# A change to a kernel

A Trainium2 kernel in raw Bass. Each change is traced through the code before it is run; then its result is given, and at the end why.

## The inputs

From the reference program:

~~~python
D_MODEL = 1024
BATCH = 1
SEQ = 512
DEPTH = 2
N_MIXERS = 2
EPS = 1e-6
NEG_INF = -1e30
HG_HEADS = 8
HG_DK = 128
HG_DV = D_MODEL // HG_HEADS
HG_CHUNK = 64
NSA_HEADS = 16
NSA_KV = 4
NSA_GROUP = NSA_HEADS // NSA_KV
NSA_HD = D_MODEL // NSA_HEADS
CMP_LEN = 32
CMP_STRIDE = 16
SEL_LEN = 64
SEL_TOPK = 16
WINDOW = 512
Q_BLOCK = 32
FORCED_SCORE = 1e4
D_FF = 2816
CONV_W = 3
DEPTH_2 = 1
D_MIX = D_MODEL
ATT_WIDTH = D_MIX // 2
POOL_WIDTH = D_MIX - ATT_WIDTH
HEAD_DIM = 64
N_HEADS = ATT_WIDTH // HEAD_DIM
IDX_HEADS = 4
IDX_DIM = 64
IDX_ROPE_DIM = 32
INDEX_TOPK = 256
POOL_WINDOWS = (2, 4, 8, 16)
N_POOL_GROUPS = len(POOL_WINDOWS)
POOL_CH = POOL_WIDTH // N_POOL_GROUPS
ROPE_THETA = 10000.0
NORM_EPS = 1e-6
Q_BLOCK_2 = 128
IN_SPLITS = (ATT_WIDTH, ATT_WIDTH, ATT_WIDTH, IDX_HEADS * IDX_DIM, IDX_DIM, IDX_HEADS, POOL_WIDTH)
IN_COLS = sum(IN_SPLITS)
_drawn_inputs = setup_inputs
def setup_inputs(seed=0):
    out = dict(first_inputs(seed))
    for name, value in second_inputs(seed + 1).items():
        if name != "x":
            out[name + "_2"] = value
    return out
def setup_inputs(seed=0):
    import zlib
    import numpy as np
    out = dict(_drawn_inputs(seed))
    spreads = {}
    factors = {'norm_mix': 4.153,
     'norm_ffn': 4.608,
     'hg_gnorm': 6.855,
     'nsa_cmp_pe': 4.018,
     'ffn_conv_b': 6.146,
     'ffn1_norm_2': 4.722,
     'mix_norm_2': 4.058,
     'q_norm_2': 8.0,
     'k_norm_2': 8.0,
     'ffn2_norm_2': 7.487,
     'pool_scale_2': 2.713}
    for name, (base, spread) in spreads.items():
        noise = np.random.default_rng([zlib.crc32(name.encode()), seed]).standard_normal(out[name].shape)
        drawn = base * np.exp(spread * noise) if base else spread * noise
        out[name] = __import__('jax').numpy.asarray(drawn.astype(out[name].dtype))
    for name, factor in factors.items():
        out[name] = (out[name] * factor).astype(out[name].dtype)
    return out
~~~

## The kernel

This version passes the check below. Parts that the changes do not touch are left out, as marked.

~~~python
import numpy as np
import concourse.bass as bass
import concourse.mybir as mybir
F32 = mybir.dt.float32
F32R = mybir.dt.float32r
I32 = mybir.dt.int32
ALU = mybir.AluOpType
ACT = mybir.ActivationFunctionType
AX = mybir.AxisListType
P = 128
S = 512
D = 1024
KD = D // P
TT = S // P
# ... lines 15 to 20 left out
FIRST = 5
UP_GROUPS = KF // 2
LN_EXP = 6
LINE = 256
def constants():
    p = np.arange(P)[:, None]
    cols, at = [], {}
    def put(name, a):
        a = np.asarray(a, np.float32).reshape(P, -1)
        at[name] = (sum(c.shape[1] for c in cols), a.shape[1])
# ... lines 31 to 34 left out
    for m in range(5):
        hs = 1 << m
        own = (p // (2 * hs) == f // (2 * hs)) & (p // hs % 2 == 0) & (f // hs % 2 == 1)
# ... lines 38 to 41 left out
    tok = (np.arange(TT)[None, :, None] * P + p[:, :, None])
# ... lines 43 to 45 left out
    for tag, half in (("", 32), ("_i", 16)):
# ... lines 47 to 58 left out
    def up(self, key, by=1):
        self.n += by
        assert (self.name, key) not in self.found, (self.name, key)
        self.found[self.name, key] = self.n
        return self.sem, by
    def more(self, key, by=16):
# ... lines 65 to 67 left out
    def at(self, key):
        if not self.table:
            return self.sem, 1
        return self.sem, self.table[self.name, key]
# ... lines 72 to 74 left out
    def wait_ge(self, sem, value):
        if self.passed.get(sem.name, 0) < value:
            self.e.wait_ge(sem, value)
            self.passed[sem.name] = value
# ... lines 79 to 99 left out
class Kernel:
# ... lines 101 to 125 left out
    def memory(self):
# ... lines 127 to 144 left out
        self.ps = nc.alloc_psum_tensor("ps", [P, 8, S], F32)
# ... lines 146 to 150 left out
        self.rows = sb("vec_rows", [P, 4, P], at=ar + 16384)
# ... lines 152 to 154 left out
        at = ar + 81920 + 5 * 512
# ... lines 156 to 163 left out
        self.nq = sb("nsa_q", [P, 16, S], F32R, at=ar)
        self.nk = sb("nsa_k", [P, 8, S], F32R, at=ar + 32768)
        self.nk_lo = sb("nsa_k_lo", [P, 8, S], F32R, at=self.m_at + 12288)
# ... lines 167 to 172 left out
        at = [self.m_at]
# ... lines 174 to 218 left out
        place = {n: ar + 45056 + 8192 * j for j, n in enumerate(("t1", "t2", "t3", "t4"))}
# ... lines 220 to 253 left out
        io, at, used = self.io, {}, [0] * 4
# ... lines 255 to 272 left out
        self.units, self.loads, self.load_at, self.slot, self.slot_before, self.raw_before = [], [], {}, [], [], []
# ... lines 274 to 276 left out
        def load(key, pieces, slot=None):
# ... lines 278 to 291 left out
        def one(pieces, width=512):
# ... lines 293 to 358 left out
    def moving(self, feature, kt):
        if feature.startswith("t"):
            return self.feat[feature][:, kt, 0, :], self.feat[feature][:, kt, 1, :]
        kt, tok = kt + 4 * (feature[1] == "2"), slice(256 * (feature[2] == "2"), 256 * (feature[2] == "2") + 256)
# ... lines 363 to 379 left out
MOD_BESIDE = [(0, 2, 0), (0, 3, 1), (0, 4, 2), (0, 5, 3), (1, 0, 0), (1, 1, 0), (1, 2, 1), (1, 3, 2), (1, 4, 3), (1, 5, 4)]
POOL_SQUARES = ("hg", "ffn_a", "nsa")
HALVES = (1, 0)
# ... lines 383 to 411 left out
OUT_PAIRS = {"hg": (0, 1, 2, 3), "nsa": (0, 1, 2, 3), "dsa": (2, 3, 0, 1)}
DSA_GROUPS = (("index", 1536, 324), ("k", 512, 512), ("q", 0, 512), ("u", 1860, 512), ("v", 1024, 512))
INDEX, KEYS, QUERIES, POOLED, VALUES = range(5)
# ... lines 415 to 436 left out
        key, slot, pieces = K.loads[n]
# ... lines 438 to 463 left out
    for half in halves_of("ffn_d"):
# ... lines 465 to 484 left out
    tensor_norm_rest(K, "nsa", 5)
# ... lines 486 to 515 left out
    for part in range(2):
# ... lines 517 to 521 left out
        ins = K.nc.tensor.matmul(K.ps[:, bank, n:n + 1], K.m_acc[:, slot, n * P:(n + 1) * P], K.ones[:, 0:1], start=True, stop=True)
# ... lines 523 to 525 left out
    for half in range(2):
        for slot in range(4):
# ... lines 528 to 533 left out
        ins = K.nc.tensor.transpose(K.ps[:, bank + n // 4, n % 4 * P:(n % 4 + 1) * P], K.mod_rows[:, n * P:(n + 1) * P], K.ident)
# ... lines 535 to 550 left out
        bank, total = (4 if tag == "ffn_c" else 0) + n, K.plain_sum[s]
        K.pe.wait_ge(*K["squares_by_vector"].at((s, 7)))
        K.pe.wait_ge(*K["x_new"].at((tag, norm_order(tag)[5])))
        ins = K.nc.tensor.matmul(K.ps[:, bank, :], K.ones, total[:, :], start=True, stop=True)
# ... lines 555 to 558 left out
def tensor_unit_products(K, tag, u, items, done=None, midway=None):
    n = 0
    for at, (out, lhsT, rhs, start, stop) in enumerate(items):
        if midway and 2 * at == len(items):
            midway()
        ins = K.nc.tensor.matmul(out, lhsT, rhs, start=start, stop=stop)
# ... lines 565 to 574 left out
def feature_items(K, u, banks, moving=None, count=KD, by_bank=False, first=0):
# ... lines 576 to 584 left out
def token_items(K, u, banks, width, by_bank=False, features=None, count=KD):
# ... lines 586 to 589 left out
    for kk, t in sorted(order, key=lambda o: o[1]) if by_bank else order:
        kt, w = 2 * u[1] + kk, slice(kk * 512, kk * 512 + width)
        out, tok = K.ps[:, banks[t], 0:width], slice(t * P, (t + 1) * P)
# ... lines 593 to 595 left out
def hid_items(K, u, n, banks, by_token, by_bank=False):
    items, pair = [], n % UP_GROUPS
    hi, lo, hid_hi, hid_lo = K.hi(u), K.lo(u), K.ring_hi[n % 2], K.ring_lo[n % 2]
    order = [(kk, t) for kk in range(2) for t in range(4)]
    for kk, t in sorted(order, key=lambda o: o[1]) if by_bank else order:
        out, opens, ends = K.ps[:, banks[t], :], pair == kk == 0, pair == UP_GROUPS - 1 and kk == 1
        if by_token:
            w, tok = slice(kk * 512, kk * 512 + 512), slice(t * P, (t + 1) * P)
# ... lines 604 to 610 left out
def tensor_first_unit(K, h_tag, u0, banks, width=None):
# ... lines 612 to 630 left out
def tensor_group(K, h_tag, u0, banks, width=None, beside=None, tag=None, midway=None, first=False):
# ... lines 632 to 640 left out
        at = (u0 + u, pairs[u])
# ... lines 642 to 672 left out
    at, banks, before = K.unit["hg", n, gi] + u, range(4, 8), beside_levels(i - 1) if i else ("q", 1, 3)
# ... lines 674 to 678 left out
        ins = K.nc.tensor.matmul(out, lhsT, rhs, start=start, stop=stop)
# ... lines 680 to 690 left out
def tensor_hgrn_mix(K):
    nc, pe = K.nc, K.pe
    def scores(m, h):
        n = level_number(m, h)
        q, _, k = hgrn_tiles(K, h)
        if m < 0:
            evac_wait(K, pe, ("hg", "q", n % 4))
            evac_wait(K, pe, ("hg", "q", h))
            pe.wait_ge(*K["small_vec"].at(("k", h)))
        else:
            pe.wait_ge(*K["hg_key"].at(made_with(h, max(m, 1))))
            if m:
                pe.wait_ge(*K["hg_query"].at(made_with(h, m)))
        if m == 6:
            pe.wait_ge(*placed(K, level_number(5, 4 + h) if h < 2 else n - 2))
        elif n >= 4:
            pe.wait_ge(*placed(K, n - 4))
        for c in range(TT):
            first, second = slice(c * P, c * P + 64), slice(c * P + 64, (c + 1) * P)
            if m == 6:
                ins = nc.tensor.matmul(K.ps[0:64, level_bank(m, h), second], k[:, first], q[:, second], start=True, stop=True)
            elif m == 5:
                s, t = c * P, c * P + 64
                nc.tensor.matmul(K.ps[0:32, level_bank(m, h), s + 32:s + 64], k[:, s:s + 32], q[:, s + 32:s + 64], start=True, stop=True)
                ins = nc.tensor.matmul(K.ps[64:96, level_bank(m, h), t + 32:t + 64], k[:, t:t + 32], q[:, t + 32:t + 64], start=True, stop=True)
            else:
                nc.tensor.matmul(K.ps[0:64, level_bank(m, h), first], k[:, first], q[:, first], start=True, stop=True)
                ins = nc.tensor.matmul(K.ps[64:P, level_bank(m, h), second], k[:, second], q[:, second], start=True, stop=True)
        ins.then_inc(*K["hg_scores"].up(n))
# ... lines 720 to 744 left out
    def output(h):
# ... lines 746 to 752 left out
        else:
            pe.wait_ge(*K["squared"].at(("head", h - 2)))
# ... lines 755 to 761 left out
    def square_sum(h):
        pe.wait_ge(*K["squared"].at(("head", h)))
# ... lines 764 to 782 left out
        for after, fn in ((2, turn), (3, carry), (5, square_sum), (4, output)):
# ... lines 784 to 789 left out
    two = slice(2 * p, 2 * p + 2)
# ... lines 791 to 794 left out
    tile, at = K.decay_at[m] if m else (K.proj[:, 8:16, :].rearrange("p h t -> p (h t)"), 0)
# ... lines 796 to 809 left out
def tensor_out_unit(K, tag, i, u):
    gi, pair = HALVES[i], OUT_PAIRS[tag][u]
    at = K.unit[tag + "_out", gi] + u
    K.pe.wait_ge(*K["h_low"].at((tag + "_out", 2 * pair + 1)))
# ... lines 814 to 816 left out
MOD_AMID = {"ffn_a": (1, 0), "ffn_b": (5, 4)}
MODS_IN_SECOND_HALF = {2: 2, 4: 3, 8: 4}
def tensor_ffn(K, tag):
    pe = K.pe
    before = PLAIN_BEFORE.get(tag)
# ... lines 822 to 838 left out
        tensor_group(K, tag, K.unit[tag, g], up_banks(tag, g), beside=beside if before and g == 0 else None,
                     first=g == 0 and not before)
    if tag in FAST:
        tensor_fast_up(K, tag, emptied)
    for h, half in enumerate(halves_of(tag)):
# ... lines 844 to 847 left out
        for pair in range(UP_GROUPS):
            u, final = K.unit[tag, "down"] + h * UP_GROUPS + pair, pair == UP_GROUPS - 1
            pe.wait_ge(*K["hid_low"].at((tag, h * UP_GROUPS + pair) if tag in FAST else (tag, pair, 1)))
# ... lines 851 to 865 left out
            if tag in MOD_AMID and h == 0 and pair == 8:
                part, slot = MOD_AMID[tag]
                emptied(UP_GROUPS - 1)
                pe.wait_ge(*K["mod_unit_added"].at((1, part, KD - 1)))
                tensor_mod_columns(K, (1, part), slot, 0)
            if tag == "ffn_a" and h and pair in MODS_IN_SECOND_HALF:
                part = MODS_IN_SECOND_HALF[pair]
                pe.wait_ge(*K["x_new"].at((tag, norm_order(tag)[3])))
                pe.wait_ge(*K["mod_unit_added"].at((1, part, KD - 1)))
                tensor_mod_columns(K, (1, part), part - 1, part + 3)
            if h and 1 <= pair < 5:
                if tag == "ffn_d":
                    tensor_store(K, pair - 1, halves_of(tag)[0])
# ... lines 879 to 881 left out
        before = PLAIN_BEFORE[tag]
# ... lines 883 to 888 left out
    before = {"ffn_a": "hg", "ffn_b": "nsa"}[tag]
# ... lines 890 to 900 left out
    pe, ps = K.pe, K.ps
    for g, product in fast_order():
        u, (_, feature, role) = K.unit[tag, g, product], PRODUCTS[product]
        bank, opens = fast_bank(tag, g, role), product in OPENING
# ... lines 905 to 971 left out
        if u < 2:
            hidden(u)
SLOTS = ((3,), (2, 0), (1,))
SLOT_OF = {3: 0, 2: 1, 0: 1, 1: 2}
IN_SLOT = {3: 0, 2: 0, 0: 384, 1: 0}
ROW_AT = {3: 0, 2: 512, 0: 896, 1: 1024}
KEY_AT = {0: 0, 1: 512, 3: 896, 2: 1024}
UNITS = 32
def unit_of(u):
# ... lines 981 to 986 stand in the diff
HEADS = 8
def dsa_kept(K, e, u, bank):
# ... lines 989 to 1004 stand in the diff
        if u:
            kept(u - 1, bank)
        for n, (t, k) in enumerate(tiles):
            at = ROW_AT[t] + k * P
            ins = nc.tensor.transpose(K.ps[:, bank, n * P:(n + 1) * P], K.n_p[u % 3][:, at:at + P], K.ident)
        ins.then_inc(*K["nsa_turned"].up((u, bank)))
    def kept(u, bank):
        pe.wait_ge(*K["nsa_kept_vec" if bank == 5 else "nsa_kept_act"].at((u, bank)))
    def values(v, tiles):
        p, br = v // 2, v % 2
        i = p // 2
        if br == 0 and tiles[0] == 0 and p:
            pe.wait_ge(*K["h_low"].at(("nsa_out", p - 1)))
        for k in tiles:
            kept(2 * v + 1, {0: 4, 1: 5, 3: 5, 2: 6}[k])
            w = (TT - k) * P
            for u in (2 * v, 2 * v + 1):
                ins = nc.tensor.matmul(K.ps[own_rows(u), OUT_BANK, k * P:S], K.nv[:, k, 64 * i + 256 * br:64 * i + 256 * br + 64],
                                       K.n_pT[u % 2][:, KEY_AT[k]:KEY_AT[k] + w], start=br == 0 and k == 0, stop=False)
# ... lines 1024 to 1036 left out
    def compressed_keys():
# ... lines 1038 to 1040 left out
        for rows in (slice(0, 64), slice(64, P)):
            ins = nc.tensor.matmul(K.ps[rows, 6, 0:128], K.w2[0:64, :], hs[0:64, :, :], start=True, stop=True)
# ... lines 1043 to 1047 left out
    def compressed(i, step):
        if step == 0:
# ... lines 1050 to 1052 left out
            for j in range(4):
                head, cols = 4 * i + j, slice(96 - 32 * j, 224 - 32 * j)
                nc.tensor.matmul(K.ps[:, 7, :], K.kc[:, i, cols], K.nq[:, head, :], start=j == 0, stop=False)
                ins = nc.tensor.matmul(K.ps[:, 7, :], K.kc_lo[:, i, cols], K.nq[:, head, :], start=False, stop=j == 3)
# ... lines 1057 to 1061 left out
            ins.then_inc(*K["c_scores"].up(i))
        elif step == 5:
            pe.wait_ge(*K["c_scaled"].at(i))
            for t in range(TT):
                ins = nc.tensor.transpose(K.ps[:, 7, t * P:(t + 1) * P], K.spc[:, t * P:(t + 1) * P], K.ident)
            ins.then_inc(*K["c_turned"].up(i))
    nsa_evac(K, pe, 2)
    nsa_evac(K, pe, 4)
    pe.wait_ge(*K["key_twice"].at((3, 1, 1)))
# ... lines 1071 to 1078 stand in the diff
            tensor_stay_busy(K, 4, 6)
            turn_gates()
        if n == UNITS + 2:
            tensor_out_unit(K, "nsa", 0, 0)
        if n == 0:
            compressed_keys()
        if v is not None:
            values(v, (0, 1, 3, 2))
            if v % 2:
# ... lines 1088 to 1105 left out
        tensor_out_unit(K, "nsa", 0, u)
    K.pe.wait_ge(*K["h_low"].at(("nsa_out", KD - 1)))
    for u in range(4):
        tensor_out_unit(K, "nsa", 1, u)
def dsa_evac(K, e, gi, n):
    e.wait_ge(*K["act_evac"].at(("dsa", gi, n)))
def tensor_dsa_in(K):
    nc, pe = K.nc, K.pe
    def index_heads():
        for n, (cols, rows) in enumerate(((slice(0, P), P), (slice(P, 2 * P), P), (slice(2 * P, 2 * P + 64), 64))):
            dsa_evac(K, pe, INDEX, n)
            pe.wait_ge(*K["rotated_v"].at("i"))
            for t in range(TT):
                ins = nc.tensor.transpose(K.ps[0:rows, n, t * P:(t + 1) * P], K.ti[:, t, cols], K.ident)
            ins.then_inc(*K["index_heads"].up(n))
    def index_scores(t):
# ... lines 1122 to 1125 left out
        for h in range(4):
            rows = own_rows(h)
            if t < 3:
                pe.wait_ge(*K["relu"].at((t + 1, h)))
            nc.tensor.matmul(K.ps[:, h, 0:w], K.iT[rows, h // 2, t * P:(t + 1) * P], K.iT[rows, 2, 0:w], start=True, stop=True) \
# ... lines 1131 to 1170 left out
def tensor_dsa_mix(K):
    nc, pe = K.nc, K.pe
    def scores(u, slot):
        rows, p = own_rows(u), u // 2
        if u:
            pe.wait_ge(*K["dsa_max"].at((u - 1, SLOTS[slot][-1])))
        else:
            dsa_evac(K, pe, VALUES, SCORE_BANKS[slot])
        for t in SLOTS[slot]:
            w, tok = (t + 1) * P, slice(t * P, (t + 1) * P)
            out = K.ps[:, score_bank(t), IN_SLOT[t]:IN_SLOT[t] + w]
            nc.tensor.matmul(out, K.dq_hi[rows, p, tok], K.dk_hi[rows, p, 0:w], start=True, stop=False)
            nc.tensor.matmul(out, K.dq_lo[rows, p, tok], K.dk_hi[rows, p, 0:w], start=False, stop=False)
            nc.tensor.matmul(out, K.dq_hi[rows, p, tok], K.dk_lo[rows, p, 0:w], start=False, stop=True) \
                .then_inc(*K["dsa_scores"].up((u, t)))
    def turn(u, bank):
        tiles = {4: [(t, 0) for t in range(4)], 5: [(1, 1), (2, 1), (3, 1), (3, 3)], 6: [(2, 2), (3, 2)]}[bank]
# ... lines 1188 to 1254 left out
        ins = K.nc.tensor.transpose(K.ps[:, n, j * P:(j + 1) * P], K.xT[:, half * 4 + j, t * P:(t + 1) * P], K.ident)
# ... lines 1256 to 1280 left out
    if fast is not None and fast[2] in ADDED:
        act.wait_ge(*K["pool_sum"].at((*fast[:2], PRODUCTS[fast[2]][0])))
    elif fast is not None and fast[2] in WEIGHTS_IN:
# ... lines 1284 to 1290 left out
def scalar_start(K):
    nc, act = K.nc, K.act
    nc.scalar.dma_start(K.const[:, :], K.io["const"]).then_inc(*K.first_rows_landed.more("all"))
    for tile, first, n, src in K.vec_at.values():
        if tile == 0:
            nc.scalar.dma_start(K.rows[first:first + n, tile, :], src).then_inc(*K.first_rows_landed.more("all"))
# ... lines 1297 to 1299 left out
    for kt in range(KD):
        act.wait_ge(*K["x_turned"].at(kt))
        nc.scalar.activation(K.xT[:, kt, :], K.ps[:, kt % 4, :], ACT.Copy).then_inc(*K["x_in"].up(kt))
# ... lines 1303 to 1323 left out
def scalar_rstd(K, tag):
    act, rstd = K.act, K.scratch[tag][2]
    act.wait_ge(*K["x_squares_summed"].at((tag, norm_order(tag)[-1])))
    K.nc.scalar.activation(rstd[:, :], K.ps[:, norm_bank(tag), :], ACT.Ln, bias=K.eps, scale=1.0 / D).then_inc(*K["rstd"].up((tag, "ln")))
    act.wait_ge(*K["rstd"].at((tag, "ln")))
    K.nc.scalar.activation(rstd[:, :], rstd[:, :], ACT.Exp, scale=-0.5).then_inc(*K["rstd"].up(tag))
def scalar_norm_apply(K, tag, h_tag, bias, need=None):
# ... lines 1331 to 1336 left out
        K.nc.scalar.activation(hi, t, ACT.Identity, bias=bias(kt)).then_inc(*K["h_high"].up((h_tag, kt)))
# ... lines 1338 to 1341 left out
def scalar_norm(K, tag, h_tag, bias, need=None):
# ... lines 1343 to 1353 left out
def scalar_plain_square(K, tag, n):
    kt = norm_order(tag)[n]
    K.act.wait_ge(*K["x_new"].at((tag, kt)))
    for s in PLAIN_SUMS[tag]:
# ... lines 1358 to 1361 left out
        K.nc.scalar.activation(K.plain_sq[s][n % 2][:, :], K.xT[:, kt, :], ACT.Square,
                               scale=K.v["final_norm"][:, kt:kt + 1] if s == "final" else 1.0).then_inc(*K["squared"].up((s, n)))
def scalar_plain_rstd(K, tag):
    nc, act, (s, *second) = K.nc, K.act, PLAIN_SUMS[tag]
    r, bank = (K.rstd_first if second else K.rstd_of[tag])[:, :], 4 if tag == "ffn_c" else 0
    scalar_ln_exp(K)
    act.wait_ge(*K["x_squares_summed"].at((s, "all")))
    ins = nc.scalar.activation(r, K.ps[:, bank, :], ACT.Ln, bias=K.eps, scale=1.0 / D)
    if tag == "ffn_c":
        ins = nc.scalar.activation(K.token_rstd, K.ps[:, bank + 1, 0:TT], ACT.Ln, bias=K.eps, scale=1.0 / D)
    ins.then_inc(*K["rstd"].up((tag, "ln")))
    act.wait_ge(*K["rstd"].at((tag, "ln")))
    ins = nc.scalar.activation(r, r, ACT.Exp, scale=-0.5)
    if tag == "ffn_c":
        ins = nc.scalar.activation(K.token_rstd, K.token_rstd, ACT.Exp, scale=-0.5)
    ins.then_inc(*K["rstd"].up(tag))
    if second:
        r = K.rstd_of[tag][:, :]
        act.wait_ge(*K["final_step"].at("squares"))
        nc.scalar.activation(r, r, ACT.Ln, bias=K.eps, scale=1.0 / D).then_inc(*K["rstd"].up(("final", "ln")))
        act.wait_ge(*K["rstd"].at(("final", "ln")))
        nc.scalar.activation(r, r, ACT.Exp, scale=-0.5).then_inc(*K["rstd"].up("final"))
def scalar_hgrn_in(K):
    nc, act = K.nc, K.act
    F, GT = KD, 3 * KD
    for i, n in enumerate("fq"):
        for gi in range(2):
# ... lines 1389 to 1394 left out
            for j in range(4):
                b, kt = 4 * gi + j, 4 * gi + j
                src = K.ps[:, b, :]
                if n == "f":
                    nc.scalar.activation(K.hg_kk[:, kt, :], src, ACT.Sigmoid, scale=-1.0).then_inc(*K["small_act"].up(("k", kt)))
# ... lines 1400 to 1406 left out
    for u in range(4):
        if u == 3:
            for j in (0, 2):
                summed_beside(K, act, "q", 1, j)
                nc.scalar.activation(K.proj[:, 4 + j, :], K.ps[:, 4 + j, :], ACT.Copy).then_inc(*K["act_evac"].up(("hg", "q", 4 + j)))
# ... lines 1412 to 1414 left out
def scalar_hgrn_mix(K):
    nc, act = K.nc, K.act
    def place(m, h):
        n, hs = level_number(m, h), 1 << m
        act.wait_ge(*K["hg_scores"].at(n))
        act.wait_ge(*placed(K, level_number(4, h)))
        for r in range(0, P, 2 * hs):
            rows, cols = slice(r, r + hs), slice(r + hs, r + 2 * hs)
            ins = nc.scalar.activation(chunks(K.hg_scT[:, h, :])[rows, :, cols], chunks(K.ps[:, level_bank(m, h), :])[rows, :, cols], ACT.Copy)
        ins.then_inc(*K["hg_placed_act"].up(n))
    def keep_turned(h):
# ... lines 1426 to 1428 left out
        nc.scalar.activation(K.hg_kdT[h % 2][:, :], K.ps[:, 4 + h % 2, :], ACT.Copy).then_inc(*K["hg_turned_kept"].up(h))
    def square(h):
        act.wait_ge(*K["hg_out"].at(h))
        nc.scalar.activation(hgrn_tiles(K, h)[2], K.ps[:, 2 + h % 2, :], ACT.Square).then_inc(*K["squared"].up(("head", h)))
    def rstd(h):
# ... lines 1434 to 1436 left out
        nc.scalar.activation(r, K.ps[:, 7, :], ACT.Ln, bias=K.eps, scale=1.0 / P).then_inc(*K["head_rstd"].up((h, "ln")))
        act.wait_ge(*K["head_rstd"].at((h, "ln")))
        nc.scalar.activation(r, r, ACT.Exp, scale=-0.5).then_inc(*K["head_rstd"].up(h))
    def high(h):
        act.wait_ge(*K["gated_g"].at(h))
        nc.scalar.activation(K.h_hi[:, h, :], hgrn_tiles(K, h)[0], ACT.Copy).then_inc(*K["h_high"].up(("hg_out", h)))
# ... lines 1443 to 1452 left out
        tiles = range(4) if n == "g" else (0, 2)
# ... lines 1454 to 1468 left out
        for after, fn in ((2, keep_turned), (5, rstd), (4, square), (6, high)):
# ... lines 1470 to 1503 left out
    K.nc.scalar.add_instruction(mybir.InstLoadActFuncSet(name=K.nc.get_next_instruction_name(), act_func_set_id=LN_EXP, ins=[], outs=[]))
# ... lines 1505 to 1508 left out
def scalar_features(K, tag, u):
    before = PLAIN_BEFORE.get(tag)
# ... lines 1511 to 1515 left out
    if u >= 4:
        name = ("t1", "t3", "t2", "t4")[u - 4]
        K.act.wait_ge(*K["feature_made"].at((tag, name)))
        K.nc.scalar.activation(K.feat[name][:, :, 0, :], K.feat_raw[name][:, :, 1, :], ACT.Copy).then_inc(*K["h_high"].up((tag, name)))
def scalar_fast_up(K, tag, conv):
# ... lines 1521 to 1527 left out
    def begin_conv(g):
# ... lines 1529 to 1532 left out
        for j in range(2):
            f = 2 * g + j
            nc.scalar.activation(K.gate_buf[:, j, :], K.gate_raw[:, j, :], ACT.Identity, bias=bias[:, f:f + 1], scale=wt[:, 2, f:f + 1]) \
            .then_inc(*K["act_evac"].up((tag, "conv", g, j)))
    for n, (g, product) in enumerate(order):
        if 0 < n < len(order) + SPL - 3:
            scalar_split(K, first + n + 3)
        if product == "p1":
# ... lines 1541 to 1543 left out
            nc.scalar.activation(K.u2[:, :, :], first_sum(g), ACT.Copy).then_inc(*K["first_copied"].up((tag, g)))
            if conv is not None and g > PLAIN_GROUPS:
                gate(g - 1)
        elif product == "p2" and conv is not None:
# ... lines 1548 to 1550 left out
            nc.scalar.activation(K.gate_raw[:, :, early], first_sum(g), ACT.Copy).then_inc(*K["act_evac"].up((tag, "gate", g)))
# ... lines 1552 to 1560 left out
def scalar_hid_high(K, tag, n):
    pair, act = n % UP_GROUPS, K.act
# ... lines 1563 to 1566 left out
    act.wait_ge(*K["hid_gated"].at((tag, pair, 1) if pair < PLAIN_GROUPS else (tag, pair)))
    K.nc.scalar.activation(K.ring_hi[n % 2][:, :, :], K.hid[:, 2 * pair:2 * pair + 2, :], ACT.Copy).then_inc(*K["hid_high"].up((tag, n)))
def scalar_ffn(K, tag, conv=False):
    nc, act = K.nc, K.act
    for g in range(PLAIN_GROUPS if tag in FAST else UP_GROUPS):
# ... lines 1572 to 1586 left out
        for j in range(0 if tag in FAST else 2):
            act.wait_ge(*K["hid_gated"].at((tag, g, j)))
            nc.scalar.activation(K.hid_hi[:, 2 * g + j, :], K.cb[j][:, :], ACT.Copy).then_inc(*K["hid_high"].up((tag, g, j)))
# ... lines 1590 to 1615 left out
def scalar_x_by_token(K, t, half):
# ... lines 1617 to 1619 left out
    K.nc.scalar.activation(K.out_tok[:, t, half * 512:(half + 1) * 512], K.ps[:, 4 + t, :], ACT.Copy).then_inc(*K["x_by_token_kept"].up(t))
def scalar_nsa_in(K):
    nc, act = K.nc, K.act
    def evac(gi, n):
        b = 4 * (gi % 2) + n
        act.wait_ge(*K["unit_multiplied"].at(K.unit["nsa", gi] + 3))
        if gi == 0:
            for half in range(2):
                ins = nc.scalar.activation(K.nc_kv[0:64, n // 2, n % 2 * 2 + half, :], K.ps[64 * half:64 * half + 64, b, :], ACT.Copy)
            ins.then_inc(*K["act_evac"].up(("nsa", gi, n)))
# ... lines 1630 to 1636 stand in the diff
                ins = nc.scalar.activation(K.nk[own, 2 * n + half, :], K.ps[own, b, :], ACT.Copy)
            ins.then_inc(*K["act_evac"].up(("nsa", gi, n)))
        elif n % 2 == 0:
            nc.scalar.activation(K.nv[:, n, :], K.ps[:, b, :], ACT.Copy).then_inc(*K["act_evac"].up(("nsa", gi, n)))
    for gi in range(6):
        u0 = K.unit["nsa", gi]
        if gi == 5:
            for n in range(4):
                evac(4, n)
        for u in range(4):
# ... lines 1647 to 1652 left out
def scalar_nsa_mix(K):
    nc, act = K.nc, K.act
    def weights(u, t):
        at, w = ROW_AT[t], (t + 1) * P
        sc, j = K.n_p[u % 3][:, at:at + w], u % 3
        act.wait_ge(*K["nsa_max"].at((u, t)))
        nc.scalar.activation(sc, sc, ACT.Exp, bias=K.n_mx[:, j, t:t + 1], scale=-1.0, accum_out=K.n_rs[:, j, t:t + 1]) \
            .then_inc(*K["nsa_exp"].up((u, t)))
    def keep_turned(u, bank):
        at, w = {4: (0, 512), 6: (1024, 256)}[bank]
# ... lines 1663 to 1665 left out
        nc.scalar.activation(K.n_pT[u % 2][:, at:at + w], K.ps[:, bank, 0:w], ACT.Copy).then_inc(*K["nsa_kept_act"].up((u, bank)))
    def high(p):
        act.wait_ge(*K["nsa_pair"].at(p))
        nc.scalar.activation(K.h_hi[:, p, :], K.ps[:, OUT_BANK, :], ACT.Copy).then_inc(*K["h_high"].up(("nsa_out", p)))
# ... lines 1670 to 1673 left out
    def compressed(i, step):
        if step == 0:
# ... lines 1676 to 1678 left out
            nc.scalar.activation(K.c_sT[:, :], K.ps[:, 7, :], ACT.Copy).then_inc(*K["c_kept"].up(i))
# ... lines 1680 to 1682 left out
        elif step == 5:
# ... lines 1684 to 1686 left out
            nc.scalar.activation(K.c_pT[:, :], K.ps[:, 7, :], ACT.Copy).then_inc(*K["c_probs"].up(i))
# ... lines 1688 to 1690 left out
    for n in range(UNITS + 4):
        if n >= 7 and n % 4 == 3:
            high((n - 7) // 4)
# ... lines 1694 to 1707 left out
        if n == 0:
            act.wait_ge(*K["c_value"].at(0))
            act.wait_ge(*K["c_zero"].at("keys"))
            nc.scalar.activation(K.kc[:, :, 96:128], K.ps[:, 6, 0:128].rearrange("p (a b) -> p a b", a=4), ACT.Copy) \
# ... lines 1712 to 1714 left out
def scalar_dsa_in(K):
    nc, act = K.nc, K.act
    def index_heads():
        act.wait_ge(*K["rotated_v"].at("i"))
        for n in range(2):
            act.wait_ge(*K["index_heads"].at(n))
            nc.scalar.activation(K.iT[:, n, :], K.ps[:, n, :], ACT.Copy).then_inc(*K["index_kept"].up(n))
        act.wait_ge(*K["index_heads"].at(2))
        nc.scalar.activation(K.iT[0:64, 2, :], K.ps[0:64, 2, :], ACT.Copy)
        nc.scalar.activation(K.iT[64:P, 2, :], K.ps[0:64, 2, :], ACT.Copy).then_inc(*K["index_kept"].up(2))
# ... lines 1725 to 1736 left out
    def head_rstd(name, n):
        ss = K.ss[:, n, :]
        act.wait_ge(*K["head_summed"].at(name))
        nc.scalar.activation(ss, ss, ACT.Ln, bias=K.eps, scale=1.0 / 64).then_inc(*K["head_rstd"].up(("dsa", name, "ln")))
        act.wait_ge(*K["head_rstd"].at(("dsa", name, "ln")))
        nc.scalar.activation(ss, ss, ACT.Exp, scale=-0.5).then_inc(*K["head_rstd"].up(("dsa", name)))
    def heads_high(name, dst, base, scale):
        for p in range(4):
            act.wait_ge(*K["heads_turned"].at((name, p)))
            nc.scalar.activation(dst[:, p, :], K.ps[:, base + p, :], ACT.Copy, scale=scale).then_inc(*K["heads_high"].up((name, p)))
    def evac(gi, n):
# ... lines 1748 to 1756 left out
        nc.scalar.activation(dst[:, n, :], K.ps[:, 4 * (gi % 2) + n, 0:width], ACT.Copy,
                             scale=1.0 if gi == POOLED else K.token_rstd[:, n:n + 1]).then_inc(*K["act_evac"].up(("dsa", gi, n)))
# ... lines 1759 to 1788 left out
def scalar_dsa_mix(K):
    nc, act = K.nc, K.act
    def weights(u, t):
        at, w = ROW_AT[t], (t + 1) * P
# ... lines 1793 to 1796 left out
    def keep_turned(u, bank):
        at, w = {4: (0, 512), 6: (1024, 256)}[bank]
# ... lines 1799 to 1801 left out
        nc.scalar.activation(K.d_pT[u % 2][:, at:at + w], K.ps[:, bank, 0:w], ACT.Copy).then_inc(*K["dsa_kept_act"].up((u, bank)))
    def high(v):
        act.wait_ge(*K["dsa_out"].at(v))
        nc.scalar.activation(K.h_hi[:, v, :], K.ps[:, OUT_BANK, :], ACT.Copy).then_inc(*K["h_high"].up(("dsa_out", v)))
    def pool_mean(n):
        d = K.pool_buf[n % 2][:, n, :]
        act.wait_ge(*K["pool_corrected"].at(n))
        nc.scalar.activation(d, d, ACT.Copy, scale=1.0 / (2 << n)).then_inc(*K["pool_mean"].up(n))
# ... lines 1810 to 1862 left out
def vector_mod_unit(K, m):
    dve, (layer, part, slot), kt = K.dve, MOD_BESIDE[m // KD], m % KD
# ... lines 1865 to 1867 left out
        ins = K.nc.vector.tensor_scalar(acc, raw, c, None, ALU.mult)
    else:
        dve.wait_ge(*K["mod_unit_added"].at((layer, part, kt - 1)))
        ins = K.nc.vector.scalar_tensor_tensor(acc, raw, c, acc, ALU.mult, ALU.add)
    ins.then_inc(*K["mod_unit_added"].up((layer, part, kt)))
def vector_mod_add(K, layer, part, bank):
    K.dve.wait_ge(*K["mod_summed"].at((layer, part)))
    K.nc.vector.tensor_tensor(K.mod[:, layer, part, :], K.ps[:, bank, 0:KD], K.mod_b[:, layer, part, :], ALU.add) \
        .then_inc(*K["mod_ready"].up(f"mod{layer}{part}"))
# ... lines 1877 to 1882 left out
def vector_scales(K, layer, part, gain):
    dst = K.mod[:, layer, part, :]
    K.dve.wait_ge(*K["mod_ready"].at(f"mod{layer}{part}"))
    K.nc.vector.scalar_tensor_tensor(dst, dst, 1.0, K.v[gain][:, layer * KD:(layer + 1) * KD], ALU.add, ALU.mult) \
        .then_inc(*K["mod_ready"].up(f"ms{layer}{part}"))
def vector_start(K):
# ... lines 1889 to 1902 left out
    nc.vector.tensor_tensor(e1, l1, mx, ALU.subtract).then_inc(*K["small_vec"].up("lb_less"))
    dve.wait_ge(*K["small_act"].at("c"))
    for u in range(2 * KD):
        part, kt, slot = u // KD, u % KD, u % FIRST
# ... lines 1907 to 1930 left out
def vector_norm_apply(K, tag, h_tag, scale, bias, need=None):
# ... lines 1932 to 1936 left out
    def low(kt):
        t, hi, lo = nt[kt % 4][:, :], K.h_hi[:, kt, :].bitcast(F32), K.h_lo[:, kt, :]
        dve.wait_ge(*K["h_high"].at((h_tag, kt)))
        nc.vector.scalar_tensor_tensor(lo, t, bias(kt), hi, ALU.add, ALU.subtract).then_inc(*K["h_low"].up((h_tag, kt)))
# ... lines 1941 to 2031 left out
def vector_hgrn_mix(K):
# ... lines 2033 to 2036 left out
        n, (_, _, _, scT, ps) = level_number(-1, 2 * p + 1), hgrn_pair(K, p)
# ... lines 2038 to 2040 left out
    def place(m, p):
        n, hs, (_, _, _, scT, ps) = level_number(m, 2 * p + 1), 1 << m, hgrn_pair(K, p)
        blocks = P // (2 * hs)
        own = lambda ap: ap.rearrange("p (c n a t) -> p c n a t", c=2 * TT, a=2, t=hs)[:, :, :, 1, :]
        mask = halves(K.c2[f"level{m}"].bitcast(I32), hs)[:, :, 1, :].unsqueeze(1).broadcast_to([P, 2 * TT, blocks, hs])
        dve.wait_ge(*K["hg_scores"].at(n))
        dve.wait_ge(*K["hg_placed"].at(n - KD))
        nc.vector.copy_predicated(own(scT), mask, own(ps)).then_inc(*K["hg_placed"].up(n))
# ... lines 2049 to 2109 left out
    def low(h):
# ... lines 2111 to 2148 left out
        for after, fn in ((3, states), (5, normed), (6, low)):
# ... lines 2150 to 2172 left out
def vector_out_proj(K, tag, gain, beside=None):
# ... lines 2174 to 2202 left out
def vector_features(K, tag, u):
# ... lines 2204 to 2208 left out
    def made(name, a, b):
        nc.vector.tensor_tensor(K.feat_raw[name][:, :, 1, :], a, b, ALU.subtract).then_inc(*K["feature_made"].up((tag, name)))
    def low(name):
# ... lines 2212 to 2229 left out
def vector_fast_up(K, tag, conv):
    nc, dve, first, before = K.nc, K.dve, K.unit[tag, PLAIN_GROUPS, "p5"], PLAIN_BEFORE.get(tag)
    gate_buf, gate_raw, u2 = K.gate_buf, K.gate_raw, K.u2[:, :, :]
    early, late = slice(0, 256), slice(256, 512)
    part = lambda g, name: K["up_part"].at((tag, g, name))
    made = lambda g, name: K["up_part"].up((tag, g, name))
    two = lambda g: K.hid[:, 2 * g:2 * g + 2, :]
# ... lines 2237 to 2247 left out
    def gated(g):
        dve.wait_ge(*K["silu"].at((tag, g)))
        dve.wait_ge(*(part(g, "up0") if before is None else part(g, "scaled")))
        nc.vector.tensor_tensor(two(g), two(g), gate_buf[:, :, :], ALU.mult).then_inc(*K["hid_gated"].up((tag, g)))
    order = fast_order()
    for n, (g, product) in enumerate(order):
# ... lines 2254 to 2264 left out
        if product == "p6":
            dve.wait_ge(*K["first_copied"].at((tag, g)))
            nc.vector.tensor_tensor(u2, bank(g, "W"), u2, ALU.subtract).then_inc(*made(g, "u2"))
            dve.wait_ge(*part(g, "u2"))
            nc.vector.tensor_tensor(two(g)[:, :, late], u2, bank(g, "Z"), ALU.add).then_inc(*made(g, "u3"))
            dve.wait_ge(*part(g, "u3"))
            nc.vector.tensor_tensor(two(g)[:, :, late], two(g)[:, :, late], bank(g, "Y"), ALU.subtract).then_inc(*made(g, "up1"))
# ... lines 2272 to 2276 left out
        elif product == "p3":
            late_gate = gate_buf if conv is None else gate_raw
            nc.vector.tensor_tensor(late_gate[:, :, late], bank(g, "Y"), u2, ALU.subtract).then_inc(*made(g, "gate1"))
            if conv is None:
                dve.wait_ge(*part(g, "gate1"))
# ... lines 2282 to 2292 left out
def vector_hid_low(K, tag, n):
    pair, ring = n % UP_GROUPS, n % 2
# ... lines 2295 to 2297 left out
def vector_ffn(K, tag, gain, conv=None):
    nc, dve, cb = K.nc, K.dve, [K.cb_of(tag, j) for j in range(2)]
    before = PLAIN_BEFORE.get(tag)
    if conv is not None:
        wt, bias = K.v[f"conv_w{conv}"].rearrange("p (w k) -> p w k", w=3), K.v[f"conv_b{conv}"]
    for g in range(PLAIN_GROUPS if tag in FAST else UP_GROUPS):
# ... lines 2304 to 2348 left out
        for j in range(0 if tag in FAST else 2):
            hi = K.hid_hi[:, 2 * g + j, :]
            dve.wait_ge(*K["hid_high"].at((tag, g, j)))
            nc.vector.tensor_tensor(K.hid_lo[:, 2 * g + j, :], cb[j], hi.bitcast(F32), ALU.subtract) \
# ... lines 2353 to 2384 left out
def vector_nsa_in(K):
# ... lines 2386 to 2396 left out
    def evac(gi, n):
        b = 4 * (gi % 2) + n
        dve.wait_ge(*K["unit_multiplied"].at(K.unit["nsa", gi] + 3))
        if gi == 0:
            dve.wait_ge(*K["act_evac"].at(("nsa", gi, n)))
            for half in range(2):
                ins = nc.vector.tensor_copy(K.nc_kv[64:P, n // 2, n % 2 * 2 + half, 0:S - 1], K.ps[64 * half:64 * half + 64, b, 1:S])
            ins.then_inc(*K["dve_evac"].up(("nsa", gi, n)))
        elif gi < 3:
# ... lines 2406 to 2413 stand in the diff
            for half in range(2):
                own = own_rows(half)
                ins = nc.vector.tensor_tensor(K.nk_lo[own, 2 * n + half, :], K.ps[own, b, :], K.nk[own, 2 * n + half, :].bitcast(F32),
                                              ALU.subtract)
            ins.then_inc(*K["dve_evac"].up(("nsa", gi, n)))
        elif n % 2:
            nc.vector.tensor_copy(K.nv[:, n, :], K.ps[:, b, :]).then_inc(*K["dve_evac"].up(("nsa", gi, n)))
    for gi in range(6):
        u0 = K.unit["nsa", gi]
# ... lines 2423 to 2441 left out
def vector_nsa_mix(K):
    nc, dve = K.nc, K.dve
    s3 = K.spc[:, :].rearrange("p (r n) -> p r n", n=32)
    def scores(u, t):
        at, w, head = ROW_AT[t], (t + 1) * P, unit_of(u)[1]
        dve.wait_ge(*K["nsa_scores"].at((u, SLOTS[SLOT_OF[t]][-1])))
        dve.wait_ge(*K["nsa_bias"].at(head))
        if u >= 3:
            dve.wait_ge(*K["nsa_turned"].at((u - 3, 6)))
        nc.vector.tensor_tensor_reduce(K.n_p[u % 3][:, at:at + w], K.ps[:, score_bank(t), IN_SLOT[t]:IN_SLOT[t] + w],
                                       K.n_b[head % 2][:, (3 - t) * P:S], -1.0, 3e38, ALU.add, ALU.min, K.n_mx[:, u % 3, t:t + 1]).then_inc(*K["nsa_max"].up((u, t)))
# ... lines 2453 to 2460 left out
    def low(p):
        dve.wait_ge(*K["h_high"].at(("nsa_out", p)))
        nc.vector.tensor_tensor(K.h_lo[:, p, :], K.ps[:, OUT_BANK, :], K.h_hi[:, p, :].bitcast(F32), ALU.subtract) \
            .then_inc(*K["h_low"].up(("nsa_out", p)))
    def compressed_keys():
        kc_p = K.ps[:, 6, 0:128].rearrange("p (a b) -> p a b", a=4)
        dve.wait_ge(*K["c_key_high"].at(0))
        nc.vector.tensor_tensor(K.kc_lo[:, :, 96:128], kc_p, K.kc[:, :, 96:128].bitcast(F32), ALU.subtract).then_inc(*K["c_key_low"].up(0))
    def compressed_value(j):
        rows = slice(32 * j, 32 * j + 31)
        dve.wait_ge(*K["c_value"].at(0))
        dve.wait_ge(*K["c_zero_vec"].at(0))
        nc.vector.tensor_copy(K.vbd[rows, :, j, :], K.ps[rows, 6, 128:384].rearrange("p (g d) -> p g d", g=4)) \
# ... lines 2474 to 2494 left out
    for n in range(UNITS + 4):
        if n >= 7 and n % 4 == 3:
            low((n - 7) // 4)
        if 0 <= n - 3 < UNITS:
            keep_turned(n - 3)
        if n < UNITS:
            scores(n, 3)
        if 1 <= n <= UNITS:
            reciprocal(n - 1)
        if n < UNITS:
            for t in (2, 0, 1):
                scores(n, t)
# ... lines 2507 to 2526 left out
def vector_dsa_in(K):
    nc, dve = K.nc, K.dve
    rounds = iter([(t, n) for t in (3, 2, 1) for n in range(P // 8)])
    def part(t):
# ... lines 2531 to 2607 left out
def vector_dsa_scores(K, u, t):
    nc, dve = K.nc, K.dve
    at, w = ROW_AT[t], (t + 1) * P
    dve.wait_ge(*K["dsa_scores"].at((u, SLOTS[SLOT_OF[t]][-1])))
# ... lines 2612 to 2618 left out
def vector_dsa_mix(K):
# ... lines 2620 to 2624 left out
        at, w = {5: (512, 512), 6: (1024, 256)}[bank]
# ... lines 2626 to 2629 left out
    def low(v):
# ... lines 2631 to 2633 left out
    def pooled_low(n):
        dve.wait_ge(*K["h_high"].at(("dsa_out", 4 + n)))
        nc.vector.scalar_tensor_tensor(K.h_lo[:, 4 + n, :], K.ps[:, 4 + n, :], K.v["pool_scale"][:, n:n + 1],
                                       K.h_hi[:, 4 + n, :].bitcast(F32), ALU.mult, ALU.subtract).then_inc(*K["h_low"].up(("dsa_out", 4 + n)))
# ... lines 2638 to 2706 left out
        two = slice(2 * j, 2 * j + 2)
# ... lines 2708 to 2712 left out
        slot = fast_slot(g, after)
        K.pool.wait_ge(*value)
        out = K.w_raw[slot][:, :].rearrange("p (kk c) -> p kk c", kk=4)
        K.nc.gpsimd.dma_start(out, K.blocks[tag, g, block], accum_op=ALU.add).then_inc(*K.sum_landed[sum_signal(g, after)].up((tag, g, name), 16))
# ... lines 2717 to 2755 left out
def gpsimd_mod_load(K, m):
    layer, part, slot = MOD_BESIDE[m // KD]
# ... lines 2758 to 2760 left out
        before = MOD_BESIDE[(m - ahead) // KD]
# ... lines 2762 to 2809 left out
def gpsimd_nsa(K):
# ... lines 2811 to 2824 left out
    def both_halves(n):
        pool.wait_ge(*K["dve_evac"].at(("nsa", 3, n)))
        for half in range(2):
            own, other, at = own_rows(half), own_rows(half + 1), 2 * n + half
# ... lines 2829 to 2832 left out
    def scale(u):
        i, head, br = unit_of(u)
# ... lines 2835 to 2873 left out
def gpsimd_dsa(K):
    nc, pool = K.nc, K.pool
    def low(u):
# ... lines 2877 to 2898 left out
    def scale(u):
# ... lines 2900 to 2962 left out
~~~

## The check

Each version is built for the chip and then run in the instruction-level simulator with its race detector on. The run must end, and the outputs must be finite and agree with the reference within bounds. A version can fail by a data race, a semaphore race, a deadlock, NaN or inf, wrong values, a read of memory that it has not written, or a refusal by the build. The simulator fills memory that was never written with NaN and refuses most reads of bytes that still belong to an earlier tile.

## Change 1, to the kernel above

~~~diff
--- before.py
+++ after.py
@@ -981,6 +981,11 @@
     return u // 8, u // 4 * 2 + u % 2, u // 2 % 2
 def own_rows(head):
     return slice(64 * (head % 2), 64 * (head % 2) + 64)
+def high_rows(head, t):
+    return own_rows(head + (t in (0, 2)))
+def token_groups(t):
+    by_tile = t.rearrange("p (a s b) -> p a s b", s=2, b=P)
+    return by_tile[:, :, 0, :], by_tile[:, :, 1, :]
 SCORE_BANKS, OUT_BANK = (0, 1, 3), 2
 def score_bank(t):
     return SCORE_BANKS[SLOT_OF[t]]
@@ -989,16 +994,26 @@
     e.wait_ge(*K["dsa_kept_act" if bank == 4 or bank == 6 and u % 2 == 0 else "dsa_kept_vec"].at((u, bank)))
 def tensor_nsa_mix(K):
     nc, pe = K.nc, K.pe
-    def scores(u, slot):
+    def scores(u):
         i, head, br = unit_of(u)
-        if u:
-            pe.wait_ge(*K["nsa_max"].at((u - 1, SLOTS[slot][-1])))
-        for t in SLOTS[slot]:
-            w, tok = (t + 1) * P, slice(t * P, (t + 1) * P)
-            out = K.ps[:, score_bank(t), IN_SLOT[t]:IN_SLOT[t] + w]
+        def place(t):
+            w = (t + 1) * P
+            return w, slice(t * P, w), K.ps[:, score_bank(t), IN_SLOT[t]:IN_SLOT[t] + w]
+        def key_high(t):
+            if u:
+                pe.wait_ge(*K["nsa_max"].at((u - 1, SLOTS[SLOT_OF[t]][-1])))
+            w, tok, out = place(t)
             nc.tensor.matmul(out, K.nq[:, head, tok], K.nk[:, i + 4 * br, 0:w], start=True, stop=False)
-            nc.tensor.matmul(out, K.nq[:, head, tok], K.nk_lo[:, i + 4 * br, 0:w], start=False, stop=True) \
+        def key_low(t):
+            w, tok, out = place(t)
+            rows = high_rows(head, t)
+            nc.tensor.matmul(out, K.nq[rows, head, tok], K.nk_lo[rows, i + 4 * br, 0:w], start=False, stop=True) \
                 .then_inc(*K["nsa_scores"].up((u, t)))
+        for pair in ((3, 2), (0, 1)):
+            for t in pair:
+                key_high(t)
+            for t in pair:
+                key_low(t)
     def turn(u, bank):
         tiles = {4: [(t, 0) for t in range(4)], 5: [(1, 1), (2, 1), (3, 1), (3, 3)], 6: [(2, 2), (3, 2)]}[bank]
         pe.wait_ge(*K["nsa_scaled"].at(u))
@@ -1071,8 +1086,7 @@
     for n in range(UNITS + 3):
         v = (n - 4) // 2 if n % 2 == 0 and n >= 4 else None
         if n < UNITS:
-            for slot in range(3):
-                scores(n, slot)
+            scores(n)
         if n % 2 == 0 and 1 <= n < UNITS:
             compressed((n - 1) // 8, (n - 1) % 8)
         if n == 0:
@@ -1630,7 +1644,9 @@
         elif gi < 3:
             for half in range(2):
                 own, head = own_rows(half), 2 * (n + 4 * (gi - 1)) + half
-                nc.scalar.activation(K.nq[own, head, :], K.ps[own, b, :], ACT.Copy, scale=0.125).then_inc(*K["query_high"].up(("nsa", head)))
+                for rows, part in ((own, 1), (own_rows(half + 1), 0)):
+                    ins = nc.scalar.activation(token_groups(K.nq[rows, head, :])[part], token_groups(K.ps[own, b, :])[part], ACT.Copy, scale=0.125)
+                ins.then_inc(*K["query_high"].up(("nsa", head)))
         elif gi == 3:
             for half in range(2):
                 own = own_rows(half)
@@ -2406,8 +2422,9 @@
             for half in range(2):
                 own, other, head = own_rows(half), own_rows(half + 1), 2 * (n + 4 * (gi - 1)) + half
                 dve.wait_ge(*K["query_high"].at(("nsa", head)))
-                ins = nc.vector.scalar_tensor_tensor(K.nq[other, head, :], K.ps[own, b, :], 0.125, K.nq[own, head, :].bitcast(F32),
-                                                     ALU.mult, ALU.subtract)
+                for high, low, part in ((own, other, 1), (other, own, 0)):
+                    ins = nc.vector.scalar_tensor_tensor(token_groups(K.nq[low, head, :])[part], token_groups(K.ps[own, b, :])[part], 0.125,
+                                                         token_groups(K.nq[high, head, :].bitcast(F32))[part], ALU.mult, ALU.subtract)
             ins.then_inc(*K["dve_evac"].up(("nsa", gi, n)))
         elif gi == 3:
             dve.wait_ge(*K["act_evac"].at(("nsa", 3, n)))
~~~

### Trace

1. The hunks, in order.
 - Two helpers are new: `high_rows(head, t)` and `token_groups(t)`.
 - `scores(u, slot)` becomes `scores(u)`, which issues key-high and key-low products for pairs (3,2) and (0,1). It touches banks 0, 1, 3, `nq`, `nk`, `nk_lo`, `nsa_max` and `nsa_scores`. The low product now uses 64 rows.
 - The caller drops `for slot in range(3)`.
 - The scalar evacuation for gi 1 and 2 writes `nq` in two pieces, with one `query_high` increment.
 - The vector evacuation writes the residuals into the complementary pieces.

2. Layout of `nq`. `token_groups` on a [64, 512] view gives a=2, s=2, b=128. Part 0 is tiles 0 and 2, and part 1 is tiles 1 and 3, each [64, 2, 128]. For head 5, half is 1 and own is rows 64:128. ScalarE writes the high part of tiles 1, 3 in 64:128 and of tiles 0, 2 in 0:64. `high_rows(5, 3)` is `own_rows(5)`, 64:128. `high_rows(5, 2)` is `own_rows(6)`, 0:64. `True` adds as 1. Head 0 gives 0:64 for t=1, 3 and 64:128 for t=0, 2. The helper and the evacuation agree for all four tiles.

3. Is every byte of `nq` written? VectorE takes (own, other, part 1), writing low into other for tiles 1, 3. It then takes (other, own, part 0), writing low into own for tiles 0, 2. Together with ScalarE's two pieces, that is four disjoint rectangles covering 128 by 512. No piece is written twice.

4. Ordering of the evacuation. ScalarE's increment sits on the second activation of a head. The Trainium skill's PSUM page calls ScalarE's queue strict FIFO and says an engine-attached update fires on completion, so the increment stands behind both pieces. VectorE's `query_high` wait precedes both reads. `query_high` still counts one per head and `dve_evac` one per n. Both pieces read `K.ps[own, b, :]`. VectorE reads half 0's quadrants after that head's increment, while ScalarE may read half 1's, in other quadrants. The partition footprint in PSUM is as before, so no new bank conflict arises.

5. Is the mixed operand legal? For part 0, VectorE has in0 from PSUM at own and in1 from SBUF at other, starting in different quadrants. The Trainium skill's VectorE page ties the hang and the refusal to two SBUF inputs, and here there is one SBUF input and one PSUM input. Output partitions different from the input's already occur in `nc_kv[64:P]` reading PSUM rows 0:64. The shapes match in all operands.

6. Could ScalarE's write into the other rows meet an older reader of that arena? ScalarE already wrote the same columns of `nq` in both partition halves across heads, own being 0:64 for even heads and 64:128 for odd. The older tenants' exact release lines are left out, but no printed line shows a half-partition tenant there.

7. Numbers of the full product. `key_high` contracts 128 rows: `nq[:, head, tok]` against `nk[:, i + 4 * br, 0:w]`. This gives high times key plus low times key if `nk` holds the key in both halves. Swapping the halves for tiles 0, 2 leaves that sum unchanged. `compressed` also multiplies all 128 rows of `nq`, by `kc` and `kc_lo`. `compressed_keys` builds PSUM rows 0:64 and 64:128 from the same `w2[0:64]`, and both are copied over all partitions, so the swap is harmless there as well.

8. Does `nk_lo` hold the key's residual in the other half? VectorE writes only `nk_lo[own]`. The low product for tiles 0, 2 of head 0 reads the other half, where zeros would lose the term. `both_halves` waits for `dve_evac` (3, n), which is the increment after the `nk_lo` write, and names `own, other, at`. PE waits on `key_twice` (3, 1, 1), whose key has a third index beyond n and half. The copying lines 2829 to 2832 are left out. The printed wait would be later than needed for `nk` alone, since ScalarE writes that, so a copy of both tensors is what the shown lines support. The old product read all 128 rows of `nk_lo`, so the bytes are at least written. What is dropped is low times low, a second-order residual.

9. Accumulation groups. Trip u=0: high 3 (bank 0, columns 0:512), high 2 (bank 1, 0:384), low 3, low 2. Then high 0 (bank 1, 384:512), high 1 (bank 3, 0:256), low 0, low 1. Would `start=True` for tile 0 clear bits that tile 2 still needs? Tile 2's low product is issued before it, and the PSUM page says matmuls complete in program order, so group 2 is finished. Clearing touches bits, not data. The split (3,2), (0,1) keeps tiles 2 and 0 apart.

10. Row tiles. Low 3 for head 0 uses rows 0:64 into bank 0; low 2 uses 64:128 into bank 1. The next pair uses 64:128 into bank 1 and 0:64 into bank 3. Thus neighbours on different row halves have different banks, and the row-tile collision the PSUM page warns of is avoided. Between low 2 and low 0, both on the same rows of bank 1, stands the 128-row high 0, which needs every row group. Between low 0 of u and high 2 of u+1 stands an `nsa_max` wait.

11. Semaphores. `nsa_scores` rises in order 3, 2, 0, 1, the old order. VectorE reads tile 2 only after (u, 0), so bank 1 is quiet by then. `key_high` waits are `nsa_max` (u-1, 3), (u-1, 0), (u-1, 0), (u-1, 1). At u=1 and u=16, high 2 waits for (u-1, 0) before low 3 of u. VectorE makes that in its iteration u-1, after scores of u-1 already issued by PE, so no cycle forms. At u=31 nothing differs. For tiles 3 and 2 the waits guard banks 0 and 1 before overwriting; tile 1 guards bank 3.

12. Weighing. No placement, count or ordering fault followed from the printed lines. The riskiest read is the other-half read of `nk_lo`, as for tiles 0 and 2 of head 0. It is closed by the `key_twice` wait and by `both_halves` waiting on the `nk_lo` evacuation, with the copy itself unprinted. Second is the mixture of 64-row and 128-row products in bank 1, closed by in-order completion, distinct banks for opposite row halves within a unit and the `nsa_max` wait between units. The version is expected to pass.

Verdict before the run: it passes the check (chance of passing: 84 in 100).

### Result

The version passed the check. It also gave the right result on a Trainium2 chip.

## Why change 1 passed

A near version failed with a data race:

~~~text
PsumBankConflict: PSUM bank conflict (core 0): PE WRITE(ps) and the earlier PE WRITE(ps) both use PSUM bank 1, partitions 0-31, and nothing orders them: the earlier instruction is PE instruction #4482 and engine PE is only synchronized with PE instructions through #4450. PSUM collision: two Tensor Engine matmuls from different row tiles (stationary operands at SBUF partitions 64 and 0, tiling mode 64x128) write the same PSUM bank quadrant (partitions 0-127 and 0-127) without ordering. The PE array runs different row tiles of one tiling mode concurrently; on trn2 this is NRT error 1004 (PSUM_COLLISION) at 4 or more fp32 columns per matmul and silently wrong sums at 1-2 columns.
[cut]
~~~

From that version to this one:

~~~diff
--- before.py
+++ after.py
@@ -983,7 +983,8 @@
     return slice(64 * (head % 2), 64 * (head % 2) + 64)
 def high_rows(head, t):
-    return own_rows(head + (t in (1, 2)))
+    return own_rows(head + (t in (0, 2)))
 def token_groups(t):
-    return t[:, 128:384], t.rearrange("p (a b) -> p a b", b=P)[:, 0:4:3, :]
+    by_tile = t.rearrange("p (a s b) -> p a s b", s=2, b=P)
+    return by_tile[:, :, 0, :], by_tile[:, :, 1, :]
 SCORE_BANKS, OUT_BANK = (0, 1, 3), 2
 def score_bank(t):
~~~

The place that could most easily have broken is bank 1, which tiles 2 and 0 share (`SLOTS = ((3,), (2, 0), (1,))`). The change shrinks the low product to 64 rows, `K.nq[rows, head, tok]`, so it becomes a row tile at partition 0 or 64.

`return own_rows(head + (t in (0, 2)))` keeps tiles 2 and 0 on the same rows. For head 0, low 2 and low 0 both use 64:128. Tiles 3 and 1 use 0:64, but in banks 0 and 3.

The near version had `(t in (1, 2))`. For head 0 that puts low 2 at 64:128 and low 0 at 0:64, both in bank 1. The message reports bank 1 with stationary operands at partitions 64 and 0 in mode 64x128. It does not name the instructions; low 2 and low 0 are the likely pair.

Across units the row half does flip: low 0 of u=0 (head 0) uses 64:128, and low 2 of u=1 (head 1) uses 0:64. There `pe.wait_ge(*K["nsa_max"].at((u - 1, SLOTS[SLOT_OF[t]][-1])))` waits for (u-1, 0), which follows low 0.

The rule, that different row tiles may not write one bank at the same time, is in the message and the Trainium skill's PSUM page.

The trace in hindsight. Step 10 decided it: tiles 2 and 0 are "both on the same rows of bank 1". Its added support, that high 0 "needs every row group", carries no weight: high 0 is issued between low 2 and low 0 in the near version too, which was still reported.

Step 6 is false in "ScalarE already wrote the same columns of `nq` in both partition halves across heads". Columns are per head: ScalarE wrote one 64-row half of each head, and VectorE wrote the other.

Steps 6 and 8 rested on left-out lines, the arena's release and the copy in `both_halves`. The simulator pass settles the arena doubt for the checker; the pass and the chip's right result support the copied residual without showing the copy.

To carry over. When a matmul is cut from 128 contraction rows to 64, list for each PSUM bank the row half of every product that writes it. Products of opposite halves in one tiling mode that write the same bank quadrant need a wait or an explicit drain between them, and a full-row product between them did not satisfy the checker here.
